# A change to a kernel

A Trainium2 kernel in raw Bass. Each change is traced through the code before it is run; then its result is given, and at the end why.

## The inputs

From the reference program:

~~~python
D_MODEL = 1024
BATCH = 1
SEQ = 256
DEPTH = 2
DN_ALPHA = (2.0 * DEPTH) ** 0.25
DN_BETA = (8.0 * DEPTH) ** -0.25
LN_EPS = 1e-5
NEG_INF = -1e30
D_FF = 256 * ((8 * D_MODEL // 3 + 255) // 256)
MACARON_WEIGHT = 0.5
CONV_CH = D_MODEL
CONV_WIDTH = 31
SSM_D_INNER = D_MODEL
SSM_HEAD_DIM = 64
SSM_HEADS = SSM_D_INNER // SSM_HEAD_DIM
SSM_GROUPS = 4
SSM_HEADS_PER_GROUP = SSM_HEADS // SSM_GROUPS
SSM_STATE = 128
SSM_CONV_WIDTH = 4
SSM_CHUNK = 256
SSM_CONV_DIM = SSM_D_INNER + 2 * SSM_GROUPS * SSM_STATE
NSA_HEAD_DIM = 64
NSA_HEADS = D_MODEL // NSA_HEAD_DIM
NSA_KV_HEADS = 4
NSA_GQA = NSA_HEADS // NSA_KV_HEADS
CMP_LEN = 32
CMP_STRIDE = 16
CMP_HIDDEN = 2 * NSA_HEAD_DIM
SEL_BLOCK = 64
N_SELECT = 16
WINDOW = 512
Q_BLOCK = 64
FORCED_SCORE = 1e4
ROPE_THETA = 10000.0
N_BRANCH = 3
A_IN = 2 * CONV_CH
B_IN = 2 * SSM_D_INNER + 2 * SSM_GROUPS * SSM_STATE + SSM_HEADS
C_IN = NSA_HEADS * NSA_HEAD_DIM + 6 * NSA_KV_HEADS * NSA_HEAD_DIM + 3 * NSA_HEADS
def setup_inputs(seed=0):
    out = dict(first_inputs(seed))
    for name, value in second_inputs(seed + 1).items():
        if name != "x":
            out[name + "_2"] = value
    return out
def setup_inputs(seed=0):
    import zlib
    import numpy as np
    out = dict(_drawn_inputs(seed))
    spreads = {}
    factors = {'ada_b': 8.0,
     'conv_a_b': 8.0,
     'norm_a_g': 8.0,
     'norm_a_b': 8.0,
     'ssm_conv_b': 8.0,
     'ssm_a_log': 2.668,
     'ssm_d': 6.433,
     'ssm_norm_w': 8.0,
     'cmp_pe_k': 8.0,
     'cmp_pe_v': 8.0,
     'cmp_k_w1': 8.0,
     'cmp_k_w2': 8.0,
     'cmp_v_w1': 4.925,
     'cmp_v_w2': 4.173,
     'norm_mix_2': 3.054,
     'att_q_norm_2': 8.0,
     'att_k_norm_2': 8.0,
     'att_sinks_2': 61.792,
     'm_head_norm_2': 7.019}
    for name, (base, spread) in spreads.items():
        noise = np.random.default_rng([zlib.crc32(name.encode()), seed]).standard_normal(out[name].shape)
        drawn = base * np.exp(spread * noise) if base else spread * noise
        out[name] = __import__('jax').numpy.asarray(drawn.astype(out[name].dtype))
    for name, factor in factors.items():
        out[name] = (out[name] * factor).astype(out[name].dtype)
    return out
~~~

## The kernel

This version passes the check below. Parts that the changes do not touch are left out, as marked.

~~~python
from contextlib import ExitStack
import numpy as np
import concourse.bass as bass
from concourse import mybir
F32 = mybir.dt.float32
F32R = mybir.dt.float32r
BF16 = mybir.dt.bfloat16
ALU = mybir.AluOpType
ACT = mybir.ActivationFunctionType
AX = mybir.AxisListType.X
P = 128
S = 256
D = 1024
ND = D // P
DEPTH = 2
RING = 9
# ... lines 17 to 73 left out
    at, out = 0, {}
# ... lines 75 to 83 left out
CON = offsets([("ident", 128), ("mean", 128), ("ones", 128), ("neg", 128), ("tri", 384), ("eps", 1), ("eps2", 1),
# ... lines 85 to 88 left out
def constants():
    f = np.float32
    p = np.arange(P)
    con = np.zeros((P, CON["all"]), f)
    def put(a, off, name, v):
        a[:, off[name]:off[name] + v.shape[1]] = v
    put(con, CON, "ident", np.eye(P, dtype=f))
    put(con, CON, "mean", np.full((P, P), 1.0 / D, f))
    put(con, CON, "ones", np.ones((P, P), f))
    put(con, CON, "neg", np.where(p[None, :] > p[:, None], NEG, 0.0))
    tri = (p[:, None] <= p[None, :]).astype(f)
    tri3 = np.concatenate([tri, np.ones((P, P), f), tri], 1)
    put(con, CON, "tri", tri3)
    put(con, CON, "eps", np.full((P, 1), 1e-5, f))
    put(con, CON, "eps2", np.full((P, 1), 1e-6, f))
    put(con, CON, "valid", (p[:, None] >= 31).astype(f))
# ... lines 105 to 138 left out
    cos, sin = np.ones((64, S), f), np.zeros((64, S), f)
    cos[0:8] = cos[8:16] = np.cos(ang)
    sin[0:8] = sin[8:16] = np.sin(ang)
    for name, tab, by in (("cosq", cos, 0.125), ("sinq", sin, 0.125), ("cosk", cos, 1.0), ("sink", sin, 1.0)):
        put(con2, CON2, name, np.tile(tab, (2, 1)) * f(by))
    put(con2, CON2, "tri8", tri3 * f(0.125))
    return con, con1, con2
# ... lines 146 to 152 stand in the diff
    def __init__(self, per_layer, landed, done, earlier=None):
        self.n, self.landed, self.done, self.earlier = per_layer, landed, done, earlier
    def landed_before(self, slot):
        return DEPTH * self.earlier.uses(slot) if self.earlier else 0
    def done_before(self):
        return DEPTH * self.earlier.n if self.earlier else 0
    def uses(self, slot):
# ... lines 160 to 166 left out
SIGNALS1 = dict(
    layer_done=1, par=16, umod=24, uhi=24, ulo=24, hi=6 * NF + MIX1, lo=4 * NF, lo_g=2 * NF + MIX1,
    normed=1, aside=16, back=16, silu=2 * NF, hid=2 * NF, hidhi=2 * NF, hidlo=2 * NF, scaled=24, resid=24, mu=4, cent=32,
# ... lines 170 to 173 left out
SIGNALS2 = dict(
# ... lines 175 to 177 left out
    umod=16, uhi=16, ulo=16, hi=2 * NF2 + MIX2, lo=NF2, lo_g=NF2 + MIX2, aside=16, back=16)
class Buffers:
    pass
def memory(nc, ctx):
# ... lines 182 to 196 left out
    eb = sb("eb", 2048)
# ... lines 198 to 213 left out
    m.con = sb("con", CON["all"])
    m.con_of = lambda name, n=P, at=0: m.con[:, CON[name] + at:CON[name] + at + n]
    m.conb = sb("conb", max(CON1["all"], CON2["all"]))
    m.par = sb("par", PAR1["all"])
    m.cvec = sb("cvec", 16)
    m.mod = sb("mod", 72)
    m.sc1 = sb("sc1", 24)
    m.raw = sb("raw", 48)
    m.raw_moved = sb("raw_moved", 40)
# ... lines 223 to 229 stand in the diff
    m.hid, m.hidlo = tiles(pt[:, 768:1536], 3), tiles(ptr[:, 768:1536], 3)
    m.hidhi = tiles(ptr[:, 1536:2304], 3)
    m.apad = tiles(ap_[:], ND)
    m.merged = tiles(ap_[:, 0:ND * S], ND)
    m.ac = tiles(ac[:], ND)
    m.oT = m.ac
    m.xpad = tiles(xp[:], NXB)
# ... lines 237 to 245 left out
    m.kp = [eb[:, 0:960].rearrange("p (j c) -> p j c", j=16), eb[:, 1024:1984].rearrange("p (j c) -> p j c", j=16)]
# ... lines 247 to 259 left out
    m.sums = small[:, 444:452].rearrange("p (b r) -> p b r", b=2)
# ... lines 261 to 275 left out
    m.mm = pt[:, 768:1536].rearrange("p (b t) -> p b t", b=2)
    m.e = eb[:].rearrange("p (b r k) -> p b r k", b=2, r=4)
    m.ptt = pt[:].rearrange("p (b k r q) -> p b k r q", b=4, k=2, r=4)
    m.qk_raw = [ac[:, i * 256:(i + 1) * 256] for i in range(5)]
    m.hsq = [eb[:, i * 256:(i + 1) * 256] for i in range(5)]
# ... lines 281 to 297 left out
    m.ps = ctx.enter_context(nc.psum_tensor("ps", [P, 8, 512], F32))
    return m
def chunk_tile(m, i, k, a=0, b=P):
    at = (i % RING) * 1024 + k * P
# ... lines 302 to 308 left out
def product3(mm, out, m, i, k, xh, xl, start, stop, cols=(0, P), **kw):
    a, b = k * P + cols[0], k * P + cols[1]
    hi, lo = high_of(m, i)[:, a:b], low_of(m, i)[:, a:b]
    mm(out, hi, xh, start=start, stop=False, **kw)
    mm(out, hi, xl, start=False, stop=False, **kw)
    return mm(out, lo, xh, start=False, stop=stop, **kw)
def product3_tokens(mm, out, m, i, k, xh, xl, start, stop, cols=(0, P)):
    a, b = k * P + cols[0], k * P + cols[1]
    hi, lo = high_of(m, i)[:, a:b], low_of(m, i)[:, a:b]
    mm(out, xh, hi, start=start, stop=False)
    mm(out, xl, hi, start=False, stop=False)
    return mm(out, xh, lo, start=False, stop=stop)
def two(ps, bank, a=0, n=256):
    return ps[:, bank, a:a + 2 * n].rearrange("p (n t) -> p n t", n=2)
def stream_weights(sp, m, source, stream):
    def load(l, i, rounds=0):
        src = source[bass.ds(l * stream.n + i + rounds * RING, 1)].rearrange("a p n -> (a p) n")
        at = (i % RING) * 1024
        sp.dma_start(m.ring[:, at:at + 1024], src).then_inc(stream.landed[i % RING], 16)
    whole = stream.n // RING
    with sp.Fori(0, DEPTH) as l:
        for s in range(RING):
            if stream.earlier:
                sp.wait_ge(stream.done, stream.earlier.done_value(DEPTH - 1, stream.earlier.last(s)))
            sp.wait_ge(stream.done, stream.done_value(l, stream.last(s) - stream.n))
            load(l, s)
        with sp.Fori(0, whole - 1) as it:
            for s in range(RING):
                sp.wait_ge(stream.done, stream.done_value(l, s, it))
                load(l, RING + s, it)
# ... lines 339 to 348 stand in the diff
    landed, done = stream.landed, stream.done
    mm = nc.tensor.matmul
    def layer(l):
        at = lambda name, k: l * SIGNALS1[name] + k
        landed_at = lambda i, rounds=0: stream.landed_value(l, i, rounds)
        done_at = lambda i, rounds=0: stream.done_value(l, i, rounds)
        c1 = lambda name, n=P, at=0: m.conb[:, CON1[name] + at:CON1[name] + at + n]
# ... lines 356 to 362 left out
        def accumulate_ones(bank, src, signal, k0, ones):
            for n in range(ND):
                t.wait_ge(sem[signal], at(signal, k0 + n + 1))
                last = mm(ps[:, bank, 0:S], ones, src[:, n], start=n == 0, stop=n == ND - 1)
# ... lines 367 to 372 left out
        def ffn(q, cb, per):
# ... lines 374 to 387 left out
                t.wait_ge(sem["lo_g"], at("lo_g", q * (NF + MIX1) + fk + 1))
                t.wait_ge(sem["hidlo"], at("hidlo", q * NF + fk + 1))
                for n in range(ND):
                    x = product3(mm, ps[:, n // 2, (n % 2) * S:(n % 2 + 1) * S], m, i, n, m.hidhi[:, f % 3],
                                 m.hidlo[:, f % 3], start=False, stop=last, skip_group_check=True)
                x.then_inc(done, 1)
            up(cb, 0, 0)
# ... lines 395 to 402 stand in the diff
                down(cb + 3 * f + 1, f - 1, f - 1)
            down(cb + 65, 21, 21, last=True)
        ffn(0, C_FFN0, 3)
        layer_norm((0,), m.h, m.u, 4, 5, ("resid", 0))
        unit = lambda j: 4 + j % 4
        j = 0
        for n in range(8):
# ... lines 410 to 463 left out
        def out_product(i, out, src):
            t.wait_ge(landed[i % RING], landed_at(i))
# ... lines 466 to 482 left out
        for b in range(2):
            t.wait_ge(sem["kpe"], at("kpe", b + 1))
            for c in range(2):
                i = C_CK + 2 * b + c
                t.wait_ge(landed[i % RING], landed_at(i))
# ... lines 488 to 511 left out
        ident16 = m.con[0:16, CON["ident"]:CON["ident"] + 16]
# ... lines 513 to 521 left out
        tri, ones = con("tri"), con("ones")
# ... lines 523 to 525 left out
        mm(ps[:, b, 16:32], ones, adt[0], start=True, stop=False)
# ... lines 527 to 530 left out
        for h in range(4):
# ... lines 532 to 540 left out
            for n in range(4):
                f = 4 * (h % 2) + n
                last = nc.tensor.transpose(ps[:, unit(j), n * P:(n + 1) * P],
                                           m.xc[:, f, (h // 2) * P:(h // 2 + 1) * P], con("ident"))
# ... lines 545 to 547 left out
            t.wait_ge(sem["mm"], at("mm", h + 1))
# ... lines 549 to 555 left out
        for g in range(4):
# ... lines 557 to 564 left out
            for r in range(4):
# ... lines 566 to 576 left out
                mm(ps[:, unit(j), 0:S], m.con[0:16, CON["ident"] + h:CON["ident"] + h + 1].to_broadcast([16, P]),
# ... lines 578 to 613 left out
        for k in range(2):
            t.wait_ge(sem["cmx"], at("cmx", 1))
            t.wait_ge(sem["cp"], at("cp", 2))
            for g in (2 * k, 2 * k + 1):
                for a in range(2):
                    last = nc.tensor.transpose(ps[:, unit(j), (g % 2) * S + a * P:(g % 2) * S + (a + 1) * P],
                                               m.pcmp[:, a, 4 * g:4 * g + 4].rearrange("p r n -> p (r n)"),
                                               con("ident"))
# ... lines 622 to 634 left out
        def turn(i):
# ... lines 636 to 639 left out
            for k in range(a + 1):
                for r in range(4):
                    last = nc.tensor.transpose(ps[:, 2 + k, r * P:(r + 1) * P], m.e[:, i % 2, r, k * P:(k + 1) * P],
                                               con("ident"))
# ... lines 644 to 690 left out
        for n in range(8):
            if n >= 4:
                t.wait_ge(sem["scaled"], at("scaled", 5 + n))
            t.wait_ge(landed[(C_WO + n) % RING], landed_at(C_WO + n))
            for k in range(ND):
                last = mm(ps[:, unit(j), 0:S], chunk_tile(m, C_WO + n, k), m.merged[:, k], start=k == 0, stop=k == 7)
            last.then_inc(done, 1)
            j += 1
        layer_norm((3,), m.h, m.u, 0, 1, ("resid", 8))
# ... lines 700 to 706 stand in the diff
    return (r % 2) * 2 + r // 2
# ... lines 708 to 714 stand in the diff
    def layer(l):
        at = lambda name, k: l * SIGNALS1[name] + k
        landed_at = lambda i, rounds=0: stream.landed_value(l, i, rounds)
        done_at = lambda i, rounds=0: stream.done_value(l, i, rounds)
        par = lambda name, at=0, n=1: m.par[:, PAR1[name] + at:PAR1[name] + at + n]
        gate = lambda i, n: m.mod[:, (3 * i + 2) * 8 + n:(3 * i + 2) * 8 + n + 1]
        bank = lambda j: 4 + j % 4
        a.wait_ge(sem["layer_done"], at("layer_done", 1))
        a.dma_start(m.par[:], par_source[bass.ds(l, 1)].rearrange("a p n -> (a p) n")).then_inc(sem["par"], 16)
        def high(i, rounds=0):
            act(high_of(m, i), chunk_of(m, i), ACT.Copy).then_inc(sem["hi"], 1)
        def first_highs(cb):
            for i in range(cb, cb + HIGH):
                a.wait_ge(landed[i % RING], landed_at(i))
                high(i)
        def high_u(i, dst):
            for n in range(ND):
                a.wait_ge(sem["umod"], at("umod", 8 * i + n + 1))
                act(dst[:, n], m.u[:, n], ACT.Copy).then_inc(sem["uhi"], 1)
        def later_high(i, rounds=0):
            a.wait_ge(landed[i % RING], landed_at(i, rounds))
            a.wait_ge(done, done_at(i - HIGH, rounds))
            high(i)
        def ffn(q, cb, per):
# ... lines 739 to 742 left out
            def hidden_high(f, fk):
                a.wait_ge(sem["hid"], at("hid", q * NF + fk + 1))
                act(m.hidhi[:, f % 3], m.hid[:, f % 3], ACT.Copy).then_inc(sem["hidhi"], 1)
# ... lines 746 to 749 left out
                later_high(i + 4, rounds)
                later_high(i + 5, rounds)
            later_high(cb + 3)
            silu(cb + 1, 0)
            later_high(cb + 4)
            hidden_high(0, 0)
            later_high(cb + 5)
# ... lines 757 to 762 stand in the diff
            hidden_high(21, 21)
            a.wait_ge(done, done_at(cb + 65))
            for n in range(ND):
                act(m.u[:, n], ps[:, n // 2, (n % 2) * S:(n % 2 + 1) * S], ACT.Identity, scale=gate(2 * q, n))\
                    .then_inc(sem["scaled"], 1)
        def squares(k, src, dst, signal, k0, var_bank):
            for n in range(ND):
# ... lines 770 to 778 left out
        a.dma_start(aside, m.h).then_inc(sem["aside"], 16)
        a.wait_ge(sem["aside"], at("aside", 16))
# ... lines 781 to 791 left out
        for n in range(8):
            later_high(C_XBC + 2 * n + 3)
            a.wait_ge(done, done_at(C_XBC + 2 * n + 1))
            act(m.xpad[:, 2 * n:2 * n + 2, TAPS_B - 1:], two(ps, bank(j)), ACT.Copy).then_inc(copied, 1)
# ... lines 796 to 808 left out
        for n in range(4):
            later_high(C_Q + 2 * n + 3)
            a.wait_ge(done, done_at(C_Q + 2 * n + 1))
            act(m.qr[:, 2 * n:2 * n + 2], two(ps, bank(j)), ACT.Copy, scale=0.125).then_inc(copied, 1)
            later_high(C_Q + 2 * n + 4)
            j += 1
        for b, dst in enumerate((m.kc, m.vc)):
            later_high(C_KC + 2 * b + 3)
            a.wait_ge(done, done_at(C_KC + 2 * b + 1))
            for par_ in range(2):
                for nxt in range(2):
                    last = act(dst[64 * nxt:64 * nxt + 64, par_::2, 0:S - nxt],
                               two(ps[64 * par_:64 * par_ + 64], bank(j))[:, :, nxt:S], ACT.Copy)
# ... lines 822 to 824 left out
        for b in range(2):
            later_high(C_KS + 2 * b + 3)
            a.wait_ge(done, done_at(C_KS + 2 * b + 1))
            act(m.kraw[:, b], two(ps, bank(j)), ACT.Copy).then_inc(copied, 1)
# ... lines 829 to 833 left out
        for b in range(2):
            later_high(C_VS + 2 * b + 3)
            a.wait_ge(done, done_at(C_VS + 2 * b + 1))
            act(m.vt[:, b], two(ps, bank(j)), ACT.Copy).then_inc(copied, 1)
# ... lines 838 to 845 left out
        for n in range(NXB):
            if n % 2 == 0:
                a.wait_ge(done, done_at(C_GA + n // 2))
                act(m.gate_a[:, n // 2], ps[:, 2 + n // 2 % 2, 0:S], ACT.Copy).then_inc(sem["gcopy"], 1)
# ... lines 850 to 862 left out
        act(m.kcr, ps[:, bank(j), 0:60], ACT.Copy).then_inc(sem["kcr"], 1)
# ... lines 864 to 874 left out
        act(m.nacs, ps[:, bank(j), 0:32], ACT.Copy, scale=-1.0)
        act(m.dtw[:, 2], ps[0:16, bank(j), S:2 * S], ACT.Copy).then_inc(sem["acsc"], 1)
        j += 5
        for h in range(16):
            a.wait_ge(sem["arg"], at("arg", h + 1))
            act(m.ee[:, h % 2], m.ee[:, h % 2], ACT.Exp).then_inc(sem["ee"], 1)
            if h % 2 == 1:
                a.wait_ge(done, done_at(gate_b(h // 2)))
                act(m.gate_b_raw[h // 2], ps[:, bank(j + 8 * (h // 4) + (3, 7)[h % 4 // 2]), 0:S], ACT.Copy)\
# ... lines 884 to 896 left out
        for k in range(2):
            a.wait_ge(sem["ct"], at("ct", k + 1))
            act(m.ptc[:, 2 * k:2 * k + 2], two(ps, bank(j)), ACT.Copy).then_inc(sem["ptc"], 1)
# ... lines 900 to 909 left out
        def turned(i):
# ... lines 911 to 914 left out
            act(m.ptt[:, i % 4, 0:k + 1].rearrange("p k r q -> p k (r q)"), ps[:, 2:3 + k, :], ACT.Copy)\
                .then_inc(sem["ptt"], 1)
        def heads_out(g):
            a.wait_ge(sem["pv"], at("pv", 2 * g + 2))
            act(m.oT[:, 2 * g:2 * g + 2], two(ps, 0), ACT.Copy).then_inc(sem["oc"], 1)
        exps(0)
        for i in range(16):
# ... lines 922 to 926 left out
            if i % 2 == 0:
                a.wait_ge(done, done_at(C_ATT + i))
                act(m.gate_c[:, i // 2], ps[:, 1, 0:S], ACT.Copy).then_inc(sem["gcopy"], 1)
                if i < 14:
                    later_high(C_ATT + 2 + i)
                else:
                    a.dma_start(m.h, aside).then_inc(sem["back"], 16)
# ... lines 934 to 937 left out
        for n in range(ND):
            a.wait_ge(done, done_at(C_WO + n))
            act(m.u[:, n], ps[:, bank(j), 0:S], ACT.Identity, scale=gate(1, n)).then_inc(sem["scaled"], 1)
            j += 1
        first_highs(C_FFN1)
        squares(3, m.h, m.u, "cent", 16, 1)
        ffn(1, C_FFN1, 6)
# ... lines 945 to 968 stand in the diff
    tt, ts, stt = nc.vector.tensor_tensor, nc.vector.tensor_scalar, nc.vector.scalar_tensor_tensor
    def layer(l):
        at = lambda name, k: l * SIGNALS1[name] + k
        landed_at = lambda i, rounds=0: stream.landed_value(l, i, rounds)
        done_at = lambda i, rounds=0: stream.done_value(l, i, rounds)
        par = lambda name, at=0, n=1: m.par[:, PAR1[name] + at:PAR1[name] + at + n]
        c1 = lambda name, n=P, at=0: m.conb[:, CON1[name] + at:CON1[name] + at + n]
        bank = lambda j: 4 + j % 4
# ... lines 977 to 980 left out
        def scale_and_gate(i):
            ts(m.sc1[:, 8 * i:8 * i + 8], m.mod[:, (3 * i + 1) * 8:(3 * i + 2) * 8], 1.0, None, ALU.add)
# ... lines 983 to 986 left out
        tt(m.mod[:, 0:24], m.raw[:, 24:48], par("ada_b", 0, 24), ALU.add)
# ... lines 988 to 990 left out
        def modulate(i):
            for n in range(ND):
                last = ts(m.u[:, n], m.h[:, n], m.sc1[:, 8 * i + n:8 * i + n + 1],
                          m.mod[:, 24 * i + n:24 * i + n + 1], ALU.mult, ALU.add)
# ... lines 995 to 999 left out
        def residual(k0):
            for n in range(ND):
                v.wait_ge(sem["scaled"], at("scaled", k0 + n + 1))
                stt(m.h[:, n], m.h[:, n], ALPHA, m.u[:, n], ALU.mult, ALU.add).then_inc(sem["resid"], 1)
# ... lines 1004 to 1011 left out
        def norm(i, at, bank_):
# ... lines 1013 to 1019 left out
            for n in range(ND):
                last = ts(m.h[:, n], m.h[:, n], par("ln_g", 8 * i + n), par("ln_b", 8 * i + n), ALU.mult, ALU.add)
# ... lines 1022 to 1026 left out
        def ffn(q, cb, per):
            low_u(2 * q, m.uhi_ffn)
            def hidden(f, fk):
                v.wait_ge(sem["silu"], at("silu", q * NF + fk + 1))
                tt(m.hid[:, f % 3], ps[:, 4 + f % 3, S:2 * S], m.silu[:, f % 3], ALU.mult)\
                    .then_inc(sem["hid"], 1)
            def hidden_low(f, fk):
                v.wait_ge(sem["hidhi"], at("hidhi", q * NF + fk + 1))
                tt(m.hidlo[:, f % 3], m.hid[:, f % 3], m.hidhi[:, f % 3], ALU.subtract)\
                    .then_inc(sem["hidlo"], 1)
            low(cb + 3, HIGHS * q + 4)
# ... lines 1038 to 1057 stand in the diff
                hidden_low(f, f)
                if f == 19:
                    low(cb + 3 * f + 5, HIGHS * q + 3 * f + 6)
            hidden(21, 21)
            hidden_low(21, 21)
            residual(16 * q)
        modulate(0)
        first_lows(0, C_FFN0)
        ffn(0, C_FFN0, 3)
        tt(m.mod[:, 24:72], m.raw[:], par("ada_b", 24, 48), ALU.add)
# ... lines 1068 to 1071 left out
        v.nop().then_inc(sem["normed"], 1)
# ... lines 1073 to 1082 left out
        def conv(dst, src, w, b, taps, lo, hi, signal, between=()):
            for k in range(taps):
                for n in range(lo, hi):
                    if k == 0:
                        ts(dst[:, n], src[:, n, 0:S], par(w, n * taps), par(b, n), ALU.mult, ALU.add)
                    else:
                        last = stt(dst[:, n], src[:, n, k:k + S], par(w, n * taps + k), dst[:, n], ALU.mult, ALU.add)
# ... lines 1090 to 1099 left out
        for b, (src, pe) in enumerate(((m.kc, "pek"), (m.vc, "pev"))):
            v.wait_ge(sem["copied"], at("copied", 18 + b))
            for q in range(16):
                last = ts(m.kp[b][:, q].rearrange("p (g n) -> p g n", g=4), src[:, :, 2 * q:2 * q + 225:16],
                          par(pe, q), None, ALU.add)
# ... lines 1105 to 1110 left out
        def both(t, n=2, k=S):
            return t.rearrange("p (a t) -> p a t", a=1).to_broadcast([P, n, k])
        cos, sin = c1("cos", S), c1("sin", S)
        for n in range(4):
# ... lines 1115 to 1119 left out
            tt(q, q, tmp, ALU.add).then_inc(sem["rope"], 1)
            j += 1
        for n in range(8):
# ... lines 1123 to 1127 left out
            tt(k, k, tmp, ALU.add).then_inc(sem["rope"], 1)
# ... lines 1129 to 1138 left out
        tt(m.kcmp, m.kcmp, tmp, ALU.add).then_inc(sem["kcmp"], 1)
# ... lines 1140 to 1150 left out
        tt(m.dtw[:, 3], m.dtw[:, 3], m.dtw[:, 0], ALU.add)
        v.drain()
        ts(m.dtw[:, 4], m.dtw[:, 3], m.aexp[0:16], -1.0, ALU.mult, ALU.mult).then_inc(sem["dtv"], 1)
        def add_branch(branch, n, y, chunk):
# ... lines 1155 to 1160 left out
            tt(m.merged[:, n], m.merged[:, n], g, ALU.add).then_inc(sem["outm"], 1)
# ... lines 1162 to 1171 left out
        for h in range(4):
            v.wait_ge(sem["xt"], at("xt", h + 1))
            a, o = h // 2, h % 2
            dt = m.dtt[:, 16 * a + 8 * o:16 * a + 8 * o + 8].rearrange("p (h d) -> p h d", d=1).to_broadcast([P, 8, 64])
# ... lines 1176 to 1178 left out
        def exponent(h, j):
# ... lines 1180 to 1185 left out
            ts(m.ee[:, h % 2, 0:S], ps[:, bank(j), 0:S], m.nacs[:, h:h + 1], 0.0, ALU.add, ALU.min)
            ts(m.ee[:, h % 2, S:S + P], ps[:, bank(j), P:S], m.nacs[:, 16 + h:17 + h], 0.0, ALU.add, ALU.min)\
# ... lines 1188 to 1198 left out
            tt(m.mm[:, h % 2], m.ee[:, h % 2], m.cbm[:, (h // 4) % 2], ALU.mult).then_inc(sem["mm"], 1)
            if h % 4 == 2:
                first_branch(4 + h // 4, C_SSM + 3 * (h // 4) + 1, bank(s_unit + 5))
        for n in range(ND):
            v.wait_ge(sem["yh"], at("yh", 4 * (n // 2) + 4))
            stt(m.yb[:, n], m.xc[:, n], par("dsk", n), ps[:, n // 2, (n % 2) * S:(n % 2 + 1) * S], ALU.mult, ALU.add)
# ... lines 1205 to 1212 left out
        wide = lambda t, n, k: t.rearrange("p (h d) -> p h d", d=1).to_broadcast([P, n, k])
        for a in range(2):
            v.wait_ge(sem["cs"], at("cs", a + 1))
            p = m.pcmp[:, a, :, 0:CMP]
            for odd in range(2):
                s = ps[:, bank(j + odd), 0:128].rearrange("p (h n) -> p h n", h=8)[:, :, 0:CMP]
                tt(p[:, odd::2], s, both(c1("cmask", CMP, 16 * a), 8, CMP), ALU.add)
# ... lines 1220 to 1224 left out
        for a in range(2):
            p, f = m.pcmp[:, a, :, 0:CMP], m.cst[:, 1, a]
            v.wait_ge(sem["cex"], at("cex", a + 1))
            nc.vector.tensor_reduce(f, p, AX, ALU.add)
# ... lines 1229 to 1238 left out
        def maxima(i):
# ... lines 1240 to 1243 left out
            tt(diag, diag, both(con("neg"), 4, P), ALU.add)
# ... lines 1245 to 1269 left out
            add_branch(2, n, ps[:, bank(j), 0:S], C_PC + n)
            j += 1
        v.wait_ge(sem["back"], at("back", 16))
        residual(8)
        norm(1, (2, 3), 0)
        modulate(2)
        ffn(1, C_FFN1, 6)
# ... lines 1277 to 1284 stand in the diff
def gpsimd1(nc, g, m, sem, stream, ada, ada_source):
    def load(group, k):
        g.dma_start(m.ada[k], ada_source[bass.ds(group * ND + k, 1)].rearrange("a p n -> (a p) n"))\
            .then_inc(ada.landed[k], 16)
    def load_later(group, k):
        g.wait_ge(ada.used, (group - 1) * ND + k + 1)
        load(group, k)
    for k in range(ND):
        g.dma_start(m.ada[k], ada_source[k]).then_inc(ada.landed[k], 16)
    for group in range(1, 3):
        for k in range(ND):
            g.wait_ge(ada.used, (group - 1) * ND + k + 1)
            g.dma_start(m.ada[k], ada_source[group * ND + k]).then_inc(ada.landed[k], 16)
    def layer(l):
        at = lambda name, k: l * SIGNALS1[name] + k
# ... lines 1300 to 1303 left out
        i_of = lambda fk: 3 * fk + 5
        def ffn(q, cb, per):
            each = 8 // (2 * per // 3)
            g.wait_ge(sem["umod"], at("umod", 16 * q + 1))
            for k in range(ND):
                load_later(ada.group(l, q), k)
            low_down(cb + 4, q, 0)
            def steps(it, more):
                for j in range(per):
                    low_down(cb + 7 + 3 * j, q, per * it + 1 + j)
                    if more and j < 8 // each:
                        for k in range(each * j, each * j + each):
                            load_later(ada.group(l, q, it + 1), k)
            with g.Fori(0, 18 // per - 1) as it:
                steps(it, True)
            steps(18 // per - 1, False)
            for f in range(19, 21):
                low_down(cb + 3 * f + 4, q, f)
            g.wait_ge(sem["hi"], at("hi", (3 * NF + MIX1) * q + 3 * NF))
            nc.gpsimd.tensor_tensor(low_of(m, cb + 65), chunk_of(m, cb + 65), high_of(m, cb + 65),
                                    ALU.subtract).then_inc(sem["lo_g"], 1)
        ffn(0, C_FFN0, 3)
        split = [*range(C_MIX, C_CK), *(gate_b(n) for n in range(8)), *range(C_ATT, C_ATT + 16, 2)]
# ... lines 1327 to 1333 left out
def log1p(nc, v, y, z, z2, out, p):
    tt, ts, stt = nc.vector.tensor_tensor, nc.vector.tensor_scalar, nc.vector.scalar_tensor_tensor
    ts(z, y, 2.0, None, ALU.add)
# ... lines 1337 to 1345 left out
    for c in (13, 11, 9, 7, 5, 3):
        stt(p, p, 1.0 / c, z2, ALU.add, ALU.mult)
        v.drain()
    stt(out, p, 1.0, z, ALU.add, ALU.mult)
# ... lines 1350 to 1352 left out
def tensor2(nc, t, m, sem, stream):
    ps, con = m.ps, m.con_of
    landed, done = stream.landed, stream.done
    mm = nc.tensor.matmul
    def layer(l):
        at = lambda name, k: l * SIGNALS2[name] + k
        landed_at = lambda i, rounds=0: stream.landed_value(l, i, rounds)
        done_at = lambda i, rounds=0: stream.done_value(l, i, rounds)
# ... lines 1361 to 1441 left out
        for a in range(2):
            last = mm(ps[:, unit(j), 4 * a:4 * a + 4], m.ow[:, 3, a * P:(a + 1) * P],
                      m.con[0:4, CON["ident"]:CON["ident"] + 4], start=True, stop=True)
# ... lines 1445 to 1454 left out
        def turn(i):
# ... lines 1456 to 1458 left out
            for k in range(i % 2 + 1):
                for r in range(4):
                    last = nc.tensor.transpose(ps[:, 2 + k, r * P:(r + 1) * P], m.e[:, i % 2, r, k * P:(k + 1) * P],
                                               con("ident"))
# ... lines 1463 to 1487 left out
        def head_out(h):
            t.wait_ge(sem["mm"], at("mm", h + 1))
            for a, lhs in enumerate((m.vm, None)):
                o = ps[:, h, a * S:(a + 1) * S]
                left = lambda s: con("ones") if lhs is None else m.vm[:, s, h * P:(h + 1) * P]
# ... lines 1493 to 1495 left out
        for h in range(4):
# ... lines 1497 to 1505 left out
            mm(ps[:, unit(j), :], m.con[0:4, CON["ident"] + h:CON["ident"] + h + 1].to_broadcast([4, P]),
# ... lines 1507 to 1519 left out
        for b, src in enumerate((m.att, m.hm)):
            for q in range(4):
# ... lines 1522 to 1529 left out
                t.wait_ge(landed[i % RING], landed_at(i))
# ... lines 1531 to 1537 left out
        for q in range(4):
            for c in range(2):
                i = E_OUT + 2 * q + c
                t.wait_ge(landed[i % RING], landed_at(i))
# ... lines 1542 to 1558 left out
        def down(i, f, fk, last=False):
# ... lines 1560 to 1566 left out
        with t.Fori(0, 3) as it:
            for q in range(9):
                up(E_FFN + 1 + 2 * q, 1 + q, 9 * it + 1 + q)
                down(E_FFN + 2 + 2 * q, q, 9 * it + q)
# ... lines 1571 to 1576 left out
def scalar2(nc, a, m, sem, stream, par_source, aside):
    ps, con = m.ps, m.con_of
    landed, done = stream.landed, stream.done
    act = nc.scalar.activation
    def layer(l):
        at = lambda name, k: l * SIGNALS2[name] + k
        landed_at = lambda i, rounds=0: stream.landed_value(l, i, rounds)
        done_at = lambda i, rounds=0: stream.done_value(l, i, rounds)
        par = lambda name, at=0, n=1: m.par[:, PAR2[name] + at:PAR2[name] + at + n]
        bank = lambda j: 4 + j % 4
        a.wait_ge(sem["layer_done"], at("layer_done", 1))
        a.dma_start(m.par[:, 0:PAR2["all"]], par_source[bass.ds(l, 1)].rearrange("a p n -> (a p) n"))\
            .then_inc(sem["par"], 16)
        a.dma_start(aside, m.h).then_inc(sem["aside"], 16)
        def high(i):
            act(high_of(m, i), chunk_of(m, i), ACT.Copy).then_inc(sem["hi"], 1)
        def later_high(i, rounds=0):
            a.wait_ge(landed[i % RING], landed_at(i, rounds))
# ... lines 1595 to 1603 left out
        def high_u(i, dst):
            for n in range(ND):
                a.wait_ge(sem["umod"], at("umod", 8 * i + n + 1))
                act(dst[:, n], m.u[:, n], ACT.Copy).then_inc(sem["uhi"], 1)
        for i in range(HIGH):
            a.wait_ge(landed[i % RING], landed_at(i))
            high(i)
        rms(0)
        a.wait_ge(sem["aside"], at("aside", 16))
# ... lines 1613 to 1616 left out
        for n in range(3):
# ... lines 1618 to 1620 left out
            for c in range(2 if n < 2 else 1):
                act(m.qk_raw[2 * n + c], ps[:, bank(j), c * S:(c + 1) * S], ACT.Copy)
# ... lines 1623 to 1627 left out
        act(m.va, two(ps, bank(j), 0, P), ACT.Copy).then_inc(copied, 1)
# ... lines 1629 to 1635 left out
        for i, dst in ((E_QM, m.qm), (E_KM, m.km)):
            later_high(i + 3)
            a.wait_ge(done, done_at(i + 1))
            act(dst, two(ps, bank(j)), ACT.Copy).then_inc(copied, 1)
            later_high(i + 4)
            j += 1
        for q in range(2):
            later_high(E_VM + 2 * q + 3)
            a.wait_ge(done, done_at(E_VM + 2 * q + 1))
            act(m.vm[:, :, q * S:(q + 1) * S], two(ps, bank(j)), ACT.Copy).then_inc(copied, 1)
# ... lines 1646 to 1656 left out
        def gate_copy(k):
# ... lines 1658 to 1660 left out
            act(m.gate2[:, 2 * k:2 * k + 2], two(ps, k % 4), ACT.Copy).then_inc(sem["gcopy"], 1)
            if k < 6:
                later_high(E_GATE + 2 * k + 4)
            if k == 7:
                a.dma_start(m.h, aside).then_inc(sem["back"], 16)
# ... lines 1666 to 1674 left out
        act(m.ka, two(ps, bank(j)), ACT.Copy).then_inc(sem["dupc"], 1)
# ... lines 1676 to 1685 left out
        def turned(i):
            a.wait_ge(sem["tr"], at("tr", i + 1))
            k = i % 2
            act(m.ptt[:, i, 0:k + 1].rearrange("p k r q -> p k (r q)"), ps[:, 2:3 + k, :], ACT.Copy)\
                .then_inc(sem["ptt"], 1)
        def heads_out(g):
            a.wait_ge(sem["pv"], at("pv", 2 * g + 2))
            act(m.att[:, 2 * g:2 * g + 2], two(ps, g), ACT.Copy).then_inc(sem["oc"], 1)
# ... lines 1694 to 1723 left out
        for i in range(E_FFN, E_FFN + HIGH):
            a.wait_ge(landed[i % RING], landed_at(i))
# ... lines 1726 to 1731 left out
        def hidden_high(f, fk):
            a.wait_ge(sem["hid"], at("hid", fk + 1))
            act(m.hidhi[:, f % 3], m.hid[:, f % 3], ACT.Copy).then_inc(sem["hidhi"], 1)
# ... lines 1735 to 1742 left out
        with a.Fori(0, 3) as it:
            for q in range(9):
                step(E_FFN + 1 + 2 * q, 1 + q, 9 * it + 1 + q, 2 * it)
# ... lines 1746 to 1751 left out
def vector2(nc, v, m, sem, stream):
    ps, con = m.ps, m.con_of
    landed, done = stream.landed, stream.done
    tt, ts, stt = nc.vector.tensor_tensor, nc.vector.tensor_scalar, nc.vector.scalar_tensor_tensor
    def layer(l):
        at = lambda name, k: l * SIGNALS2[name] + k
        landed_at = lambda i, rounds=0: stream.landed_value(l, i, rounds)
        done_at = lambda i, rounds=0: stream.done_value(l, i, rounds)
        par = lambda name, at=0, n=1: m.par[:, PAR2[name] + at:PAR2[name] + at + n]
        c2 = lambda name, n=P, at=0: m.conb[:, CON2[name] + at:CON2[name] + at + n]
        bank = lambda j: 4 + j % 4
# ... lines 1763 to 1783 left out
        for n in range(5):
# ... lines 1785 to 1790 left out
            tt(dst, dst, m.tmp[n % 2], ALU.add).then_inc(sem["rope"], 1)
# ... lines 1792 to 1798 left out
        nc.vector.tensor_tensor_scan(w(2), w(7), w(1), 0.0, ALU.mult, ALU.add)
# ... lines 1800 to 1810 left out
        def maxima(i):
# ... lines 1812 to 1815 left out
            mask = lambda t: t.rearrange("p (a t) -> p a t", a=1).to_broadcast([P, 4, P])
            tt(s[:, :, a * P:(a + 1) * P], s[:, :, a * P:(a + 1) * P], mask(con("neg")), ALU.add)
            if a == 1:
                tt(s[:, :, 0:P], s[:, :, 0:P], mask(c2("band")), ALU.add)
# ... lines 1820 to 1827 left out
            v.nop().then_inc(sem["nmx"], 1)
        def weights(i):
            f = m.fac[:, i % 2]
            v.wait_ge(sem["ex"], at("ex", i + 1))
            tt(f, m.sums[:, i % 2], m.esink[:, i % 2], ALU.add)
# ... lines 1833 to 1853 left out
        for h in range(4):
# ... lines 1855 to 1858 left out
            ts(m.ee[:, h % 2, 0:S], ps[:, b, 0:S], m.rt[:, 0, h:h + 1], 0.0, ALU.add, ALU.min)
            ts(m.ee[:, h % 2, S:S + P], ps[:, b, P:S], m.rt[:, 1, h:h + 1], 0.0, ALU.add, ALU.min)\
# ... lines 1861 to 1865 left out
            tt(m.mm[:, h % 2], m.ee[:, h % 2], m.qkm[:, h % 2], ALU.mult).then_inc(sem["mm"], 1)
# ... lines 1867 to 1878 left out
        for b in range(2):
            for q in range(4):
# ... lines 1881 to 1886 left out
                else:
                    tt(g, y, g, ALU.mult)
                    v.drain()
                    last = tt(out, out, g, ALU.add)
# ... lines 1891 to 1893 left out
        for q in range(4):
            v.wait_ge(done, done_at(E_OUT + 2 * q + 1))
            tt(m.h[:, 2 * q:2 * q + 2], two(ps, bank(j)), m.h[:, 2 * q:2 * q + 2], ALU.add)\
# ... lines 1897 to 1919 left out
        with v.Fori(0, 3) as it:
            for q in range(9):
                step(1 + q, 9 * it + 1 + q)
# ... lines 1923 to 1925 left out
        for q in range(4):
            tt(m.h[:, 2 * q:2 * q + 2], two(ps, q), m.h[:, 2 * q:2 * q + 2], ALU.add).then_inc(sem["xres"], 1)
        v.drain()
        v.nop().then_inc(sem["layer_done"], 1)
    with v.Fori(0, DEPTH) as l:
        layer(l)
def gpsimd2(nc, g, m, sem):
    def layer(l):
        at = lambda name, k: l * SIGNALS2[name] + k
# ... lines 1935 to 1943 left out
        with g.Fori(0, 3) as it:
            for q in range(9):
                low_down(E_FFN + 4 + 2 * q, 2 * (9 * it + 1 + q) + 3)
# ... lines 1947 to 1951 left out
def build(nc, x, c, con, con1, con2, stream1, ada_w, stream2, par1, par2, aside, out):
    with ExitStack() as ctx:
        m = memory(nc, ctx)
        sem = lambda name: ctx.enter_context(nc.semaphore(name))
        sem1 = {name: sem("a_" + name) for name in SIGNALS1}
        first = Stream(N1, [sem(f"landed{s}") for s in range(RING)], sem("done"))
        sem2 = {name: sem("b_" + name) for name in SIGNALS2}
        second = Stream(N2, first.landed, first.done, first)
        ada = Modulation(sem)
        inputs, ready, silu_c, stored, con_b = sem("inputs"), sem("ready"), sem("silu_c"), sem("stored"), sem("con_b")
        block = ctx.enter_context(nc.Block())
        @block.sync
        def _(sp):
            sp.dma_start(m.cvec[:, 8:16], c).then_inc(inputs, 16)
# ... lines 1966 to 1968 left out
            sp.wait_ge(ada.used, 12)
            stream_weights(sp, m, stream1, first)
            stream_weights(sp, m, stream2, second)
            sp.wait_ge(sem2["layer_done"], 1 + DEPTH)
            sp.dma_start(out, m.h).then_inc(stored, 16)
            sp.wait_ge(stored, 16)
        @block.tensor
# ... lines 1976 to 1981 stand in the diff
            tensor2(nc, t, m, sem2, second)
        @block.scalar
# ... lines 1984 to 1990 stand in the diff
        @block.vector
        def _(v):
            nc.vector.memset(m.zero[:], 0.0)
            nc.vector.memset(m.gr, 0.0)
# ... lines 1995 to 2001 stand in the diff
            nc.vector.memset(m.ow[:, 7], 1.0)
            v.drain()
            v.nop().then_inc(sem2["layer_done"], 1)
            vector2(nc, v, m, sem2, second)
        @block.gpsimd
        def _(g):
            gpsimd1(nc, g, m, sem1, first, ada, ada_w)
            gpsimd2(nc, g, m, sem2)
# ... lines 2010 to 2014 left out
def columns(v):
# ... lines 2016 to 2024 left out
def pack1(i):
    streams, pars = [], []
    for l in range(DEPTH):
# ... lines 2028 to 2052 left out
        put("ada_b", columns(i["ada_b"][l]))
        put("ln_g", columns(i["ln_g"][l].reshape(-1)))
        put("ln_b", columns(i["ln_b"][l].reshape(-1)))
        put("aw", i["conv_a_w"][l].reshape(TAPS_A, ND, P).transpose(2, 1, 0).reshape(P, -1))
        put("ab", columns(i["conv_a_b"][l]))
        put("ag", columns(i["norm_a_g"][l]))
        put("abb", columns(i["norm_a_b"][l]))
        put("xw", i["ssm_conv_w"][l].reshape(TAPS_B, NXB, P).transpose(2, 1, 0).reshape(P, -1))
        put("xb", columns(i["ssm_conv_b"][l]))
        put("nw", columns(i["ssm_norm_w"][l]))
        put("dsk", columns(np.repeat(i["ssm_d"][l], 64)))
# ... lines 2064 to 2077 left out
def pack2(i):
    i = {k[:-2]: v for k, v in i.items() if k.endswith("_2")}
    streams, pars = [], []
    for l in range(DEPTH):
# ... lines 2082 to 2098 left out
        put("nmix", columns(i["norm_mix"][l]))
        put("nffn", columns(i["norm_ffn"][l]))
# ... lines 2101 to 2106 left out
        put("hn", columns(i["m_head_norm"][l]))
        pars.append(p)
    return np.concatenate(streams), np.stack(pars)
def kernel(**inputs):
# ... lines 2111 to 2113 left out
    con, con1, con2 = constants()
    stream1, par1 = pack1(i)
    stream2, par2 = pack2(i)
    arrays = {
        "x_t": np.ascontiguousarray(i["x"][0].T.reshape(ND, P, S).transpose(1, 0, 2)),
        "c_t": np.ascontiguousarray(columns(i["c"][0])),
        "con": con, "con1": con1, "con2": con2,
        "stream1": stream1, "ada": pack_modulation(i), "stream2": stream2, "par1": par1, "par2": par2,
# ... lines 2122 to 2125 left out
    aside = nc.dram_tensor("h_aside", (P, ND, S), F32, kind="Internal").ap()
    build(nc, *args, aside, out)
    got = run_bass_kernel_spmd(nc, [{k + "_dram": a for k, a in arrays.items()}], core_ids=[0]).results[0]["out_t"]
    return np.ascontiguousarray(np.asarray(got).transpose(2, 1, 0)).reshape(1, S, D)
~~~

## The check

Each version is built for the chip and then run in the instruction-level simulator with its race detector on. The run must end, and the outputs must be finite and agree with the reference within bounds. A version can fail by a data race, a semaphore race, a deadlock, NaN or inf, wrong values, a read of memory that it has not written, or a refusal by the build. The simulator fills memory that was never written with NaN and refuses most reads of bytes that still belong to an earlier tile.

## Change 1, to the kernel above

~~~diff
--- before.py
+++ after.py
@@ -146,7 +146,8 @@
 class Modulation:
     def __init__(self, sem):
         self.landed = [sem(f"ada_landed{k}") for k in range(ND)]
-        self.used, self.summed, self.columns = sem("ada_used"), sem("ada_summed"), sem("ada_columns")
+        self.used, self.rows, self.columns, self.kept = (sem("ada_used"), sem("ada_rows"), sem("ada_columns"),
+                                                         sem("ada_kept"))
     def group(self, l, q, it=0):
         return l * 9 + 3 + 6 * q + it
 class Stream:
@@ -223,7 +224,7 @@
     m.zero = sb("zero", 512, BF16)
     m.eb, m.pt = eb, pt
     m.ada = [buf[:, k * 1024:(k + 1) * 1024] for buf, n in ((xc, 4), (z, 2), (qr, 2)) for k in range(n)]
-    m.ada_acc = eb[:, 0:1024]
+    m.ada_rows = eb[:, 0:S]
     m.uhi_ffn = tiles(acr[:], ND)
     m.sq = tiles(eb[:], ND)
     m.silu = tiles(pt[:, 0:768], 3)
@@ -339,10 +340,20 @@
         for i in range(whole * RING, stream.n):
             sp.wait_ge(stream.done, stream.done_value(l, i - RING))
             load(l, i)
-def column_sums(t, mm, m, ada, g):
-    t.wait_ge(ada.summed, g + 1)
+def modulation_rows(t, mm, m, ada, g):
+    for k in range(ND):
+        t.wait_ge(ada.landed[k], 16 * (g + 1))
+        c = m.cvec[:, k:k + 1].to_broadcast([P, 32])
+        for j in range(4):
+            last = mm(m.ps[32 * j:32 * j + 32, 7, 0:S], c, m.ada[k][:, j * S:(j + 1) * S], start=k == 0, stop=k == ND - 1)
+        last.then_inc(ada.used, 1)
+def modulation_columns(t, mm, m, ada, g):
+    t.wait_ge(ada.rows, g + 1)
+    t.wait_ge(ada.kept, g)
     for j in range(8):
-        last = mm(m.ps[:, 7, j:j + 1], m.ada_acc[:, j * P:(j + 1) * P], m.con_of("ones", 1), start=True, stop=True)
+        q = 32 * (j // 2)
+        last = mm(m.ps[:, 7, S + j:S + j + 1], m.ada_rows[q:q + 32, (j % 2) * P:(j % 2 + 1) * P],
+                  m.con[q:q + 32, CON["ident"] + q:CON["ident"] + q + 1], start=True, stop=True)
     last.then_inc(ada.columns, 1)
 def tensor1(nc, t, m, sem, stream, ada):
     ps, con = m.ps, m.con_of
@@ -395,8 +406,10 @@
             with t.Fori(0, 18 // per) as it:
                 for j in range(per):
                     up(cb + 2 + 3 * j, 1 + j, per * it + 1 + j)
+                    if j == per - 2:
+                        modulation_rows(t, mm, m, ada, ada.group(l, q, it))
                     if j == per - 1:
-                        column_sums(t, mm, m, ada, ada.group(l, q, it))
+                        modulation_columns(t, mm, m, ada, ada.group(l, q, it))
                     down(cb + 4 + 3 * j, j, per * it + j)
             for f in range(19, NF):
                 up(cb + 3 * f - 1, f, f)
@@ -700,7 +713,8 @@
         ffn(1, C_FFN1, 6)
         layer_norm((4,), m.h, m.u, 4, 5, ("resid", 16))
     for g in range(3):
-        column_sums(t, mm, m, ada, g)
+        modulation_rows(t, mm, m, ada, g)
+        modulation_columns(t, mm, m, ada, g)
     with t.Fori(0, DEPTH) as l:
         layer(l)
 def place_of(r):
@@ -708,7 +722,10 @@
 def score_view(ps, i, a):
     b = 4 + 2 * (i % 2)
     return ps[:, b:b + 2, :].rearrange("p b (r k) -> p (b r) k", r=2)[:, :, 0:P * (a + 1)]
-def scalar1(nc, a, m, sem, stream, par_source, aside):
+def copy_rows(nc, a, m, ada, g):
+    a.wait_ge(ada.used, ND * g + ND)
+    nc.scalar.activation(m.ada_rows, m.ps[:, 7, 0:S], ACT.Copy).then_inc(ada.rows, 1)
+def scalar1(nc, a, m, sem, stream, ada, par_source, aside):
     ps, con = m.ps, m.con_of
     landed, done = stream.landed, stream.done
     act = nc.scalar.activation
@@ -757,6 +774,8 @@
             with a.Fori(0, 18 // per) as it:
                 for j in range(per):
                     step(cb + 3 + 3 * j, 1 + j, per * it + 1 + j, it * (per // 3))
+                    if j == per - 2:
+                        copy_rows(nc, a, m, ada, ada.group(l, q, it))
             for f in range(19, 21):
                 step(cb + 3 * f, f, f)
             silu(cb + 63, 21)
@@ -945,24 +964,14 @@
         squares(4, m.h, m.u, "cent", 24, 5)
     with a.Fori(0, DEPTH) as l:
         layer(l)
-def add_modulation(nc, v, m, ada, g, k):
-    v.wait_ge(ada.landed[k], 16 * (g + 1))
-    c = m.cvec[:, k:k + 1]
-    if k == 0:
-        last = nc.vector.tensor_scalar(m.ada_acc, m.ada[k], c, None, ALU.mult)
-    else:
-        last = nc.vector.scalar_tensor_tensor(m.ada_acc, m.ada[k], c, m.ada_acc, ALU.mult, ALU.add)
-    last.then_inc(ada.used, 1)
-    v.drain()
-    if k == ND - 1:
-        v.nop().then_inc(ada.summed, 1)
 def keep_columns(nc, v, m, ada, g):
     v.wait_ge(ada.columns, g + 1)
     nc.vector.tensor_copy(m.raw_moved[:], m.raw[:, 8:48])
     v.drain()
     nc.vector.tensor_copy(m.raw[:, 0:40], m.raw_moved[:])
-    nc.vector.tensor_copy(m.raw[:, 40:48], m.ps[:, 7, 0:8])
+    nc.vector.tensor_copy(m.raw[:, 40:48], m.ps[:, 7, S:S + 8])
     v.drain()
+    v.nop().then_inc(ada.kept, 1)
 def vector1(nc, v, m, sem, stream, ada):
     ps, con = m.ps, m.con_of
     landed, done = stream.landed, stream.done
@@ -1038,20 +1047,15 @@
             hidden(0, 0)
             hidden_low(0, 0)
             low(cb + 5, HIGHS * q + 6)
-            each = 8 // (2 * per // 3)
             with v.Fori(0, 18 // per) as it:
-                g = ada.group(l, q, it)
                 for j in range(per):
                     i, f, fk = cb + 3 + 3 * j, 1 + j, per * it + 1 + j
                     hidden(f, fk)
                     low(i + 3, HIGHS * q + 3 * fk + 4)
                     hidden_low(f, fk)
-                    if j < 8 // each:
-                        for k in range(each * j, each * j + each):
-                            add_modulation(nc, v, m, ada, g, k)
                     low(i + 5, HIGHS * q + 3 * fk + 6)
                     if j == per - 1:
-                        keep_columns(nc, v, m, ada, g)
+                        keep_columns(nc, v, m, ada, ada.group(l, q, it))
             for f in range(19, 21):
                 hidden(f, f)
                 low(cb + 3 * f + 3, HIGHS * q + 3 * f + 4)
@@ -1277,8 +1281,6 @@
         last = norm(2, (3, 4), 4)
         v.nop().then_inc(sem["layer_done"], 1)
     for g in range(3):
-        for k in range(ND):
-            add_modulation(nc, v, m, ada, g, k)
         keep_columns(nc, v, m, ada, g)
     with v.Fori(0, DEPTH) as l:
         layer(l)
@@ -1976,6 +1978,7 @@
         def _(t):
             t.wait_ge(inputs, 64)
             t.wait_ge(ready, 2)
+            t.wait_ge(silu_c, 1)
             t.nop().then_inc(first.done, RING)
             tensor1(nc, t, m, sem1, first, ada)
             t.wait_ge(con_b, 16)
@@ -1984,7 +1987,9 @@
         def _(a):
             a.wait_ge(inputs, 64)
             nc.scalar.activation(m.cvec[:, 0:8], m.cvec[:, 8:16], ACT.Silu).then_inc(silu_c, 1)
-            scalar1(nc, a, m, sem1, first, par1, aside)
+            for g in range(3):
+                copy_rows(nc, a, m, ada, g)
+            scalar1(nc, a, m, sem1, first, ada, par1, aside)
             a.dma_start(m.conb[:, 0:CON2["all"]], con2).then_inc(con_b, 16)
             a.wait_ge(con_b, 16)
             scalar2(nc, a, m, sem2, second, par2, aside)
@@ -1995,7 +2000,6 @@
             nc.vector.memset(m.raw[:], 0.0)
             nc.vector.memset(m.vb, 0.0).then_inc(ready, 2)
             v.wait_ge(inputs, 64)
-            v.wait_ge(silu_c, 1)
             v.nop().then_inc(sem1["layer_done"], 1)
             vector1(nc, v, m, sem1, first, ada)
             v.wait_ge(con_b, 16)
~~~

### Trace

1. The hunks in order.
- `Modulation`: `summed` goes; `rows` and `kept` arrive.
- `memory`: `ada_acc` (`eb[:, 0:1024]`) becomes `ada_rows` (`eb[:, 0:256]`).
- TensorE: `column_sums` becomes `modulation_rows` (bank 7, columns 0:256, four 32-partition outputs, increments `used`) and `modulation_columns` (bank 7, columns 256:264, waits `rows` and `kept`, increments `columns`).
- `ffn` on TensorE: rows at `per - 2`, columns at `per - 1`. Prologue: both, for g = 0, 1, 2.
- ScalarE: `copy_rows` copies bank 7 to `ada_rows`, in the loop and in the prologue.
- VectorE: `add_modulation` goes; `keep_columns` reads `ps[:, 7, S:S + 8]` and increments `kept`.
- Block bodies: the `silu_c` wait moves from VectorE to TensorE; `scalar1` gains `ada`.

2. Operand shapes. `c` is `cvec[:, k:k+1]` broadcast to [128, 32], with `m.ada[k]` [128, 256] moving, so the output is 32 partitions by 256 fp32: 1 KiB of a 2 KiB bank. Output starts are 0, 32, 64 and 96, which are the column tiles. A zero-step stationary operand already stands in `con[0:16, ...].to_broadcast([16, P])`. In `modulation_columns` both operands start at partition q = 0, 32, 64 or 96 with K = 32. These forms are legal.

3. Do the values come out right? Quadrant j holds 32 equal rows of the sums for columns 256j to 256j+255, since `start=k == 0` and `stop=k == 7` accumulate over eight k. Would the start for j = 1 clear the bits of j = 0? The Trainium skill's PSUM page confines a clear to the bank in the quadrants written, so the four groups stay separate. Output j = 5 takes q = 64 and columns 128:256 of that row, which is column block 5. The identity column `ident + q` has its single 1 at partition q, so one row is selected. Columns S+0..S+7 match the `raw[:, 40:48]` copy.

4. Written before read? `cvec[:, 0:8]` is written by the Silu with `silu_c`, and TensorE now has `t.wait_ge(silu_c, 1)`. VectorE's reads of `cvec` went with `add_modulation`, so losing its wait costs nothing there. `copy_rows` waits `ND*g + ND` on `used`: 8, 16, 24 in the prologue, each after the last k's fourth matmul. Matmuls complete in order, so all four quadrants are ready.

5. Overwrites of `ada_rows`. `copy_rows(g+1)` waits for all of rows(g+1), which follow columns(g) on TensorE, so the earlier reads of `ada_rows` are finished. Bank 7 columns 0:256 are safe from rows(g+1) overrunning copy(g), because columns(g) waits `ada.rows >= g+1` first.

6. Deadlock? In the loop with per = 3, gpsimd at j = 0 issues `low_down(cb + 7)` and then blocks in `load_later` until `used` moves, which now happens after TensorE's `up` at j = 1. That `up` and the preceding `down(cb + 4)` use lows already issued, and rows(it) needs only loads made one trip earlier. `copy_rows` waits only on TensorE, and `modulation_columns` waits on ScalarE and on `keep_columns` of the previous group. With g = 0 it waits `kept >= 0`; with g = 11 (l = 0, q = 1, it = 2) it waits 11, the number of earlier groups. No cycle shows in the printed lines.

7. What did the removed block order? Formerly column sums for g+1 waited `summed`, raised by VectorE after `add_modulation(g+1)`, which stood behind `keep_columns(g)` on the same engine. So no TensorE write to bank 7 could meet VectorE's read of it. The new `t.wait_ge(ada.kept, g)` stands in `modulation_columns`, after `modulation_rows` has written. Is rows(g+1) ordered after `keep_columns(g)` otherwise?

8. Prologue by hand. Columns(0) raises `columns` to 1. VectorE then copies `raw_moved`, drains, copies back, and reads `ps[:, 7, 256:264]`. TensorE goes straight to rows(1), whose only waits are `ada.landed[k] >= 32`. Those loads are issued by gpsimd after `used >= k + 1`, that is, during rows(0). Neither depends on VectorE. So rows(1) writes bank 7 columns 0:256 on all four quadrants unordered with VectorE's read of bank 7. The columns are disjoint, but the skill's PSUM page states that two engines on one bank and quadrant collide at different addresses too. `copy_rows(1)` on ScalarE is likewise unordered with that read, and ScalarE against VectorE reads collide as well. The same holds for g = 1 against rows(2).

9. Is the loop exposed too? rows(it) follow `up` for f = 3it + 2, which uses chunk cb + 9it + 6. VectorE makes that low at fk = 3it + 1, after `keep_columns` of the trip before. If `up` waits for its low, as the left-out body must show, the loop is ordered. The prologue has no such chain.

10. A second place. In `modulation_columns`, j = 1 uses row tile 0 and j = 2 uses row tile 32, both writing bank 7 on all 128 partitions with no wait between. The skill's PSUM page says different row tiles may not access one bank at once and leaves the ordering to software. That is a further bank conflict within one engine, though a checker that follows queue order may not flag it.

11. Remaining places. `m.ada` buffers are now read by TensorE; reloads wait `used`, raised by the reading matmuls. `kept` is raised after a drain, which covers the read of bank 7 by `keep_columns`. The left-out users of `eb` and of bank 7 in the mixing section are not judged.

12. Weighing. Values, lifetimes and progress hold. The missing order is the prologue's bank 7 access: TensorE's rows(1), and ScalarE's copy of them, against VectorE's `keep_columns(0)`. Nothing printed orders it and it comes at the start of the run. The printed `v.wait_ge(sem["yh"], at("yh", 4 * (n // 2) + 4))` waits for both halves of a bank before reading one, which suggests that bank-wide order matters here. The expected failure is a PSUM bank conflict; the doubt is whether disjoint columns are reported.

Verdict before the run: it fails with a data race (chance of passing: 30 in 100).

### Result

The version failed with a data race.

~~~text
PsumBankConflict: PSUM bank conflict (core 0): PE WRITE(ps) and the earlier PE WRITE(ps) both use PSUM bank 7, partitions 0-31, and nothing orders them: the earlier instruction is PE instruction #34 and engine PE is only synchronized with PE instructions through #32. PSUM collision: two Tensor Engine matmuls from different row tiles (stationary operands at SBUF partitions 0 and 32, tiling mode 32x128) write the same PSUM bank quadrant (partitions 0-127 and 0-127) without ordering. The PE array runs different row tiles of one tiling mode concurrently; on trn2 this is NRT error 1004 (PSUM_COLLISION) at 4 or more fp32 columns per matmul and silently wrong sums at 1-2 columns.
Prior Instruction I-612 :  PE Matmult out=[dt.float32@ps_set+3841:[[4096, 128], [1, 1]]] in=[dt.float32@con_set:[[899, 32], [1, 1]], dt.float32@eb_set+128:[[2048, 32], [1, 128]]] start_tensor_calc=True stop_tensor_calc=True tile_size=(32, 128) tile_position=(0, 0) 
Current Instruction I-613 :  PE Matmult out=[dt.float32@ps_set+3842:[[4096, 128], [1, 1]]] in=[dt.float32@con_set+28800:[[899, 32], [1, 1]], dt.float32@eb_set+65536:[[2048, 32], [1, 128]]] start_tensor_calc=True stop_tensor_calc=True tile_size=(32, 128) tile_position=(32, 0) 
~~~

## Trying a fix

Step 10 found it: I-612 and I-613 are j = 1 and j = 2, row tiles 0 and 32. Contracting all 128 partitions leaves one tile. Step 8's order needs `kept` before rows. Also, with per = 6, `load_later` at j = 0 withholds the low that `down` needs before rows at j = 4.

~~~diff
--- before.py
+++ after.py
@@ -342,4 +342,5 @@
             load(l, i)
 def modulation_rows(t, mm, m, ada, g):
+    t.wait_ge(ada.kept, g)
     for k in range(ND):
         t.wait_ge(ada.landed[k], 16 * (g + 1))
@@ -350,9 +351,8 @@
 def modulation_columns(t, mm, m, ada, g):
     t.wait_ge(ada.rows, g + 1)
-    t.wait_ge(ada.kept, g)
     for j in range(8):
         q = 32 * (j // 2)
-        last = mm(m.ps[:, 7, S + j:S + j + 1], m.ada_rows[q:q + 32, (j % 2) * P:(j % 2 + 1) * P],
-                  m.con[q:q + 32, CON["ident"] + q:CON["ident"] + q + 1], start=True, stop=True)
+        last = mm(m.ps[:, 7, S + j:S + j + 1], m.ada_rows[:, (j % 2) * P:(j % 2 + 1) * P],
+                  m.con_of("ident", 1, q), start=True, stop=True)
     last.then_inc(ada.columns, 1)
 def tensor1(nc, t, m, sem, stream, ada):
@@ -407,5 +407,5 @@
                 for j in range(per):
                     up(cb + 2 + 3 * j, 1 + j, per * it + 1 + j)
-                    if j == per - 2:
+                    if j == 1:
                         modulation_rows(t, mm, m, ada, ada.group(l, q, it))
                     if j == per - 1:
~~~

Identity column q still selects row q, now over all 128 written partitions. Waiting `kept >= g` before the rows orders TensorE, and through `used` ScalarE, after VectorE's read of bank 7. Rows at j = 1 precede `down(cb + 7)`, so the GpSimd engine can refill before its next low is needed; per = 3 keeps its place. The remaining risk is a left-out user of `eb` or bank 7, or a wait in a left-out body; it looks modest. Chance of passing: 84 in 100.

The patched version passed the check.

In this run the checker reported no unordered row tiles in bank 7, and the run ended with its outputs in bounds; nothing was run on a chip. The patch cures the reported fault. It gives up the short contraction and any overlap of rows(g+1) with `keep_columns(g)`. The `kept` hunk and the move to `j == 1` were not tested alone, so neither is proven; the claim for per = 6 also rests on the left-out body of `low_down`.

## Why change 1 failed

The deciding rule stands on the Trainium skill's PSUM page: different row tiles may not access one bank at the same time, and software must order them. Before the change, `column_sums` contracted all 128 partitions against `m.con_of("ones", 1)`, so its products shared one row tile and needed no wait between them.

A chip would be harmed: by the message, products one fp32 column wide give silently wrong sums.

For the loop, which no run tested alone, the rule is progress: an engine blocked in a wait issues none of its later work, so what raises that wait may not itself need that work.

The trace in hindsight. The outcome was right, but step 12 ranked the prologue's "TensorE's rows(1)" against `keep_columns(0)` first. The reported pair of step 10 comes earlier, inside columns(0).

Step 8's fault follows from the skill page but was never reported by a run; the patched version waits for `kept` at the head of `modulation_rows`.

Step 6 is false where it says "No cycle shows in the printed lines", and step 12's claim that "progress" holds falls with it. For the gpsimd loads it tried per = 3 only. With per = 6, gpsimd blocks at j = 0 in `load_later` for `used` from rows at j = 4, while `down` at j = 2 needs the low that gpsimd makes at j = 1. No run showed this, and the body of `low_down` is left out. The patched version puts the rows at j = 1 for both values.

Step 9 rested on the left-out body of `up`. The result settles step 10's doubt about the checker: it does report row tiles within one engine.

To carry over. When matmuls contract slices of fewer than 128 partitions, check that no two of them from different row tiles of one tiling mode write one PSUM bank quadrant without ordering. When a producer moves between loop trips, run every value of the trip parameter, here per = 3 and per = 6, for waits that come before it.
